# A change to a kernel

A Trainium2 kernel in raw Bass. Each change is traced through the code before it is run; then its result is given, and at the end why.

## The inputs

From the reference program:

~~~python
D_MODEL = 1024
BATCH = 1
SEQ = 512
DEPTH = 1
N_META = 16
BLOCK = 128
PAD = BLOCK - N_META
CHUNK = 64
HG_HEADS = D_MODEL // 128
HG_DK = 128
HG_DV = 128
HG_KDIM = HG_HEADS * HG_DK
HG_WIDTH = HG_HEADS * HG_DV
DA_HEADS = D_MODEL // 128
DA_D = 64
DA_WIDTH = DA_HEADS * 2 * DA_D
ROPE_DIM = DA_D // 4
ROPE_THETA = 500000.0
EPS = 1e-6
PROJ_SIZES = (HG_KDIM, HG_KDIM, HG_WIDTH, HG_WIDTH,
              DA_WIDTH, DA_WIDTH, DA_WIDTH, DA_WIDTH, D_MODEL, D_MODEL)
PROJ_WIDTH = sum(PROJ_SIZES)
kernel_name = "hgrn2_diffattn_gated_hybrid"
_drawn_inputs = setup_inputs
def setup_inputs(seed: int = 0) -> dict:
    key = jax.random.key(seed)
    ks = jax.random.split(key, 14)
    f32 = jnp.float32
    nrm = lambda k, shape, s: jax.random.normal(k, shape, f32) * s
    return {
        "x": nrm(ks[0], (BATCH, SEQ, D_MODEL), 1.0),
        "meta_tokens": nrm(ks[1], (N_META, D_MODEL), 1.0),
        "norm_g": 1.0 + nrm(ks[2], (DEPTH, D_MODEL), 0.02),
        "w_in": nrm(ks[3], (DEPTH, D_MODEL, PROJ_WIDTH), D_MODEL ** -0.5),
        "hg_lb_logits": nrm(ks[4], (DEPTH + 1, HG_KDIM), 0.5),
        "hg_norm_g": 1.0 + nrm(ks[5], (DEPTH, HG_DV), 0.02),
        "da_lambda": nrm(ks[6], (DEPTH, 4, DA_D), 0.1),
        "da_norm_g": 1.0 + nrm(ks[7], (DEPTH, 2 * DA_D), 0.02),
        "w_branch_a": nrm(ks[8], (DEPTH, HG_WIDTH, D_MODEL), HG_WIDTH ** -0.5),
        "w_branch_b": nrm(ks[9], (DEPTH, DA_WIDTH, D_MODEL), DA_WIDTH ** -0.5),
        "w_out": nrm(ks[10], (DEPTH, D_MODEL, D_MODEL), D_MODEL ** -0.5),
        "final_g": 1.0 + nrm(ks[11], (D_MODEL,), 0.02),
    }
def setup_inputs(seed=0):
    import zlib
    import numpy as np
    out = dict(_drawn_inputs(seed))
    spreads = {}
    factors = {'norm_g': 3.44, 'hg_norm_g': 8.0, 'da_norm_g': 8.0, 'final_g': 2.827}
    for name, (base, spread) in spreads.items():
        noise = np.random.default_rng([zlib.crc32(name.encode()), seed]).standard_normal(out[name].shape)
        drawn = base * np.exp(spread * noise) if base else spread * noise
        out[name] = __import__('jax').numpy.asarray(drawn.astype(out[name].dtype))
    for name, factor in factors.items():
        out[name] = (out[name] * factor).astype(out[name].dtype)
    return out
~~~

## The kernel

This version passes the check below. Parts that the changes do not touch are left out, as marked.

~~~python
from dataclasses import dataclass
import numpy as np
import concourse.bass as bass
from concourse import mybir
F32 = mybir.dt.float32
F32R = mybir.dt.float32r
BF16 = mybir.dt.bfloat16
U8 = mybir.dt.uint8
ALU = mybir.AluOpType
ACT = mybir.ActivationFunctionType
AX = mybir.AxisListType
P = 128
D = 1024
# ... lines 14 to 17 left out
HEADS = D // P
# ... lines 19 to 36 left out
SLOT_OF = (0, 2, 3, 1)
SETS = 2
UNITS = 4
PARTS = 7
PAIRS = ((HI, HZ), (AV, AZ), (HF, HQ), (AK, AQ))
PAIRS_A_HEAD = len(PAIRS)
PART_ORDER = (0, 1, 4, 5, 3, 6, 2)
T_ORDER = (1, 5, 2, 4)
BY_VECTOR = (0, 1, 5, 6)
BY_DMA = (3, 2, 4)
FIRST = 2 * UNITS
UNITS_END = FIRST + 2 * UNITS
GATES = KT - 2
HEAD_PAIRS = PAIRS_A_HEAD * HEADS - 2
ALL_PAIRS = HEAD_PAIRS + GATES
B0 = UNITS_END + PARTS * ALL_PAIRS + PART_ORDER.index(4) + 1
OPENED = 2 * UNITS
LOWS_OPENED = UNITS + 1
ORDER = [(d, 0) for d in range(4)] + [(d, 1) for d in range(4)] + [(d, j) for d in range(4, KT) for j in range(2)]
BRANCH_UNITS = len(ORDER)
ALL_UNITS = BRANCH_UNITS + 8
Y_BANKS = ((1, 0, 2, 3), (4, 5, 6, 7))
OUT_BANKS = ((1, 4, 0, 5), (2, 6, 3, 7))
SLOTS_FIRST = 8 * UNITS + 4 * PARTS - 2
SLOTS_A_HEAD = 2 * PARTS * PAIRS_A_HEAD
HG_STEPS = ["l1", "l2", "l4", "l8", "l16", "l32", "l64", "keys", "values", "sums", "out", "turn"]
AT_STEPS = ["s0", "s1", "values", "t0", "s2", "a0", "t1", "a1", "t2", "s3", "a2", "t3", "a3", "turn"]
HG, AT = len(HG_STEPS), len(AT_STEPS)
FIRST_HG_AT = dict(zip(HG_STEPS, (2, 6, 10, 14, 17, 20, 23, 27, 29, 31, 35, 51)))
FIRST_AT_AT = dict(zip(AT_STEPS, (16, 16, 28, 31, 32, 34, 34, 36, 37, 40, 43, 48, 50, 57)))
HG_AT = dict(zip(HG_STEPS, (2, 7, 11, 14, 18, 22, 25, 28, 30, 33, 35, 52)))
AT_AT = dict(zip(AT_STEPS, (26, 26, 28, 33, 33, 35, 35, 37, 37, 39, 42, 46, 48, 55)))
@dataclass(frozen=True)
class Pair:
    q: object
# ... lines 72 to 81 stand in the diff
    bias = np.zeros((P, SEQ), np.float32)
    bias[:, SEQ - P:] = np.where(k <= q, np.float32(0), np.float32(NEG))
    masks = np.zeros((P, len(LEVELS), 2, 2, P // 2), np.uint8)
    s = np.arange(P)[:, None]
    j = np.arange(P // 2)[None, :]
    for i, m in enumerate(LEVELS):
        for back in range(2):
            t = (j // m) * 2 * m + m * (1 - back) + j % m
            masks[:, i, back, :, :] = ((s // (2 * m) == t // (2 * m)) & ((s // m) % 2 == back))[:, None, :]
    half = ROPE_DIM // 2
    inv = np.float32(ROPE_THETA) ** (-np.arange(half, dtype=np.float32) * np.float32(2.0) / np.float32(ROPE_DIM))
    ang = np.arange(TOK, dtype=np.float32)[None, :] * inv.astype(np.float32)[:, None]
    cos, sin = np.cos(ang), np.sin(ang)
    rope = np.zeros((P, 2, TOK), np.float32)
    rope[:, 0, :] = 1.0
    for c in (0, DA_D):
        rope[c:c + half, 0], rope[c + half:c + ROPE_DIM, 0] = cos, cos
        rope[c:c + half, 1], rope[c + half:c + ROPE_DIM, 1] = -sin, sin
    return {"c_ident": ident, "c_bias": bias, "c_masks": masks, "c_rope": rope}
def build(nc, x, meta_tokens, norm_g, w_in, lb_logits, hg_norm_g, da_lambda, da_norm_g,
          w_branch_a, w_branch_b, w_out, final_g, c_ident, c_bias, c_masks, c_rope, out):
    x = x.rearrange("b s d -> (b s) d")
    out = out.rearrange("b s d -> (b s) d")
    def at(name, shape, dt, offset):
        size = int(np.prod(shape[1:])) * {BF16: 2, U8: 1}.get(dt, 4)
        return nc.alloc_sbuf_tensor_at(name, shape, dt, offset=offset), offset + (size + 31) // 32 * 32
    base = SCRATCH + 128
    uT_hi, o = at("uT_hi", [P, KT, TOK], F32R, base)
    uT_lo, o = at("uT_lo", [P, KT, TOK], F32R, o)
    t_hi, o = at("t_hi", [P, 4, KT // 2, SEQ // 2], F32R, o)
    t_raw, _ = at("t_raw", [P, 4, KT // 2, SEQ // 2], F32, o)
    t_lo, o = at("t_lo", [P, 4, KT // 2, SEQ // 2], F32R, o)
    w_raw, o = at("w_raw", [P, 2 * SETS, UNIT], F32, o)
    w_sum, o = at("w_sum", [P, SETS, BLK], F32, o)
    w_hi, o = at("w_hi", [P, UNIT_SLOTS, UNIT], F32R, o)
# ... lines 117 to 168 left out
    rows_in, o2 = at("rows_in", [2 * HEADS + 2, P], F32, o2)
# ... lines 170 to 184 left out
    lbt = cols(2 * HEADS + 2)
    f_mul, f_neg, f_add, e_0, e_1, e_m = (cols(HEADS) for _ in range(6))
# ... lines 187 to 208 left out
    pair_lo = {j: sem(f"pair_lo{j}") for j in range(PARTS)}
    part_neg = {j: sem(f"part_neg{j}") for j in BY_DMA}
# ... lines 211 to 217 left out
    part_added = {j: sem(f"part_added{j}") for j in BY_DMA}
# ... lines 219 to 222 left out
    t2_sum, t4_sum = sem("t2_sum"), sem("t4_sum")
    oahi_ready, oalo_ready = sem("oahi_ready"), sem("oalo_ready")
    v_pre, a_pre, g_pre, pe_pre = sem("v_pre"), sem("a_pre"), sem("g_pre"), sem("pe_pre")
    x_half = sem("x_half")
    u_ready_hi, u_ready_lo = sem("u_ready_hi"), sem("u_ready_lo")
    x_squared, x_ms, x_rstd, x_normed, x_turned = (sem(n) for n in (
        "x_squared", "x_ms", "x_rstd", "x_normed", "x_turned"))
    sec_taken = sem("sec_taken")
    dve_own = sem("dve_own")
    k_ready, lvl_ready, lvl_taken = sem("k_ready"), sem("lvl_ready"), sem("lvl_taken")
    hg_done, at_done = sem("hg_done"), sem("at_done")
    ktok_ready, va_ready, st_ready = sem("ktok_ready"), sem("va_ready"), sem("st_ready")
    vb_ready = sem("vb_ready")
    rotated, rothi_ready = sem("rotated"), sem("rothi_ready")
    o_squared, ms_ready, rstd_ready, on_ready, og_ready = (sem(n) for n in (
        "o_squared", "ms_ready", "rstd_ready", "on_ready", "og_ready"))
    rope_ready, gate_ready, th_ready = sem("rope_ready"), sem("gate_ready"), sem("th_ready")
    meta_scored, scores_seen = sem("meta_scored"), sem("scores_seen")
    nb_ready, exp_done, p_ready, pT_ready = sem("nb_ready"), sem("exp_done"), sem("p_ready"), sem("pT_ready")
    y_taken, m_sum, mhi_ready, mlo_ready = (sem(n) for n in ("y_taken", "m_sum", "mhi_ready", "mlo_ready"))
    o_done, o_taken, o_sq, o_half, o_gained, o_ms, o_rstd, y_left, y_right = (sem(n) for n in (
        "o_done", "o_taken", "o_sq", "o_half", "o_gained", "o_ms", "o_rstd", "y_left", "y_right"))
    def used(pr, j):
        return UNITS_END + PARTS * pr.q + PART_ORDER.index(j) + 1 + (PARTS if j == 4 else 0)
    def blk(a, i):
        return a[:, i // 2, i % 2 * BLK:(i % 2 + 1) * BLK]
    def part_at(a, j):
        return blk(a, PART_ORDER.index(j))
    def raw_at(r):
        return w_raw[:, r, :]
    def part_src(pr, j):
        a_1, a_2 = raw_at(2 * pr.set), raw_at(2 * pr.set + 1)
        return (a_1[:, 0:BLK], w_sum[:, pr.set, :], a_2[:, 0:BLK], a_1[:, BLK:], a_2[:, BLK:], a_1[:, 0:BLK],
                a_1[:, BLK:])[j]
    def sets_done(pr):
# ... lines 258 to 266 stand in the diff
        if free is not None:
            act.wait_ge(w_used, free)
        act.activation(w_hi[:, slot, :], raw_at(r), ACT.Copy).then_inc(hi_ready, 1)
        if negate:
            act.activation(w_lo[:, slot, :], raw_at(r), ACT.Copy, scale=-1.0).then_inc(unit_neg, 1)
    def unit_lo(eng, n, r, slot, ready):
        eng.wait_ge(hi_ready, n)
        eng.tensor_tensor(w_lo[:, slot, :], raw_at(r), w_hi[:, slot, :].bitcast(F32), ALU.subtract).then_inc(ready, 1)
    def part_hi(act, pr, *js):
        for j in js:
            if j == 5:
                act.wait_ge(sum2_made, pr.q + 1)
            elif j == 6:
                act.wait_ge(sum4_made, pr.q + 1)
            elif j == 1:
                act.wait_ge(s1_added[pr.set], sets_done(pr))
            elif j == 2:
                act.wait_ge(s3_added[pr.set], sets_done(pr))
            elif j == 4:
                act.wait_ge(late_loaded[pr.set], sets_done(pr))
            else:
# ... lines 288 to 294 stand in the diff
            dve.wait_ge(pair_hi[j], pr.q + 1)
            dve.tensor_tensor(part_at(w_lo, j), part_src(pr, j), part_at(w_hi, j).bitcast(F32), ALU.subtract) \
                .then_inc(pair_lo[j], 1)
    def sum_2(dve, pr):
        dve.wait_ge(s1_added[pr.set], sets_done(pr))
        dve.wait_ge(s3_added[pr.set], sets_done(pr))
        dve.wait_ge(*low_done(pr, 0))
        a_11 = raw_at(2 * pr.set)[:, 0:BLK]
        dve.tensor_tensor(a_11, w_sum[:, pr.set, :], a_11, ALU.add).then_inc(sum2_made, 1)
    def sum_4(dve, pr):
        dve.wait_ge(*low_done(pr, 3))
        dve.wait_ge(sum2_made, pr.q + 1)
        a_1 = raw_at(2 * pr.set)
        dve.tensor_tensor(a_1[:, BLK:], a_1[:, 0:BLK], a_1[:, BLK:], ALU.add).then_inc(sum4_made, 1)
    def walk(t, at_e, *dims):
        return bass.AP(t.tensor, t.offset + at_e, [list(t.ap[0])] + [list(d) for d in dims])
    HALF = SEQ // 2
    def backwards(a, k):
        return walk(a[:, k, :], META + HALF + P - 1, (P, CH // 2), (-1, P))
    def first_half(t, m):
        return walk(t, 0, (HALF + m, 2), (2 * m, HALF // (2 * m)), (1, m))
    def second_half(t, m):
        return walk(t, m, (HALF - m, 2), (2 * m, HALF // (2 * m)), (1, m))
    def hg(h, step):
        return HG * (h + 1) + HG_STEPS.index(step) + 1
    def atn(h, step):
        return AT * (h + 1) + AT_STEPS.index(step) + 1
    def s_from(b):
        return n_keys(0) if b == 1 else 0
    def n_keys(b):
        return META + (b + 1) * P
    def gates_at(d):
        if d == 0:
            return kk[:, META:TOK], walk(q_1[:, 0, :], 0, (1, SEQ))
        if d == 1:
# ... lines 330 to 332 left out
    with block:
        @block.sync
        def _(sp):
# ... lines 336 to 339 left out
            def load_pair(pr, before, h, cols):
                sp.wait_ge(pair_lo[6], before.q + 1)
# ... lines 342 to 362 left out
            def loads_of_head(h, last):
                for p in range(PAIRS_A_HEAD):
# ... lines 365 to 376 left out
            sp.dma_start(rows_in[0:2 * HEADS, :], lb_logits.rearrange("r (h p) -> (r h) p", p=P)) \
                .then_inc(rows_ready, 16)
            sp.dma_start(rows_in[2 * HEADS:2 * HEADS + 1, :], hg_norm_g).then_inc(rows_ready, 16)
            sp.dma_start(rows_in[2 * HEADS + 1:2 * HEADS + 2, :], da_norm_g).then_inc(rows_ready, 16)
# ... lines 381 to 404 left out
            with sp.Fori(0, HEADS - 2) as i:
                loads_of_head(i + 1, False)
            loads_of_head(HEADS - 1, True)
            for n in range(GATES):
                before = gate_pair(n - 2) if n >= 2 else pair_of(HEADS - 1, n + 2)
                load_pair(gate_pair(n), before, n + 2, (GA, GB))
            sp.dma_start(g_fin[:, :], final_g.rearrange("(a n) -> a n", a=1).to_broadcast([P, D])) \
                .then_inc(xres_loaded, 16)
            for u, (d, j) in enumerate(ORDER):
                if u < 4:
                    before = gate_pair(GATES - 2 + u // 2)
                    sp.wait_ge(pair_lo[6], before.q + 1)
# ... lines 417 to 426 left out
                    load(u % 4, w_out[4 * half + c:4 * half + c + 1, :, :])
                if half == 0:
                    for i in range(CH):
                        sp.dma_start(x_res[:, i, :], x[i * P:(i + 1) * P, :]).then_inc(xres_loaded, 16)
            for i in range(CH):
                sp.wait_ge(y_right, i + 1)
                sp.dma_start(out[i * P:(i + 1) * P, 512:], y_out[:, i, 512:]).then_inc(right_stored, 16)
            sp.wait_ge(left_stored, 16 * CH)
            sp.wait_ge(right_stored, 16 * CH)
        @block.gpsimd
        def _(pool):
            pool.memset(half_neg, -0.5).then_inc(g_pre, 1)
            for tail in (pT[:, CH, :], v_b[:, CH, :], v_a[:, CH, :], k_tok[:, CH - 1, :]):
                pool.memset(tail, 0.0).then_inc(g_pre, 1)
            pool.wait_ge(g_pre, 1)
            for n, i in enumerate(X_ORDER):
                m = P if i < CH else META
                pool.wait_ge(x_ms, n + 1)
                pool.tensor_tensor(rstd[0:m, i:i + 1], ms[0:m, i:i + 1], half_neg[0:m, 0:1], ALU.pow) \
                    .then_inc(x_rstd, 1)
            def add_unit(n, r, slot):
                pool.wait_ge(unit_neg, n + 1)
                pool.sem_inc(adds_begun, 1)
                pool.dma_start(w_lo[:, slot, :], raw_at(r), accum_op=ALU.add).then_inc(unit_added[n], 16)
            def add_s3(pr):
                r = 2 * pr.set
                pool.wait_ge(w_loaded[r], 16 * pr.loads)
                pool.wait_ge(w_loaded[r + 1], 16 * pr.loads)
                pool.sem_inc(adds_begun, 1)
                pool.dma_start(raw_at(r + 1)[:, 0:BLK], raw_at(r)[:, 0:BLK], accum_op=ALU.add) \
                    .then_inc(s3_added[pr.set], 16)
            def add_s1(pr):
                pool.wait_ge(base_loaded[pr.set], sets_done(pr))
                pool.wait_ge(late_loaded[pr.set], sets_done(pr))
                pool.sem_inc(adds_begun, 1)
# ... lines 462 to 468 stand in the diff
                pool.wait_ge(ms_ready, n)
                pool.tensor_tensor(rstd[:, 0:CH], ms[:, 0:CH], half_neg[:, 0:CH], ALU.pow).then_inc(rstd_ready, 1)
            def head(h):
                p_0, p_1_, p_2, p_3 = (pair_of(h, p) for p in range(PAIRS_A_HEAD))
                for pr, after, ahead in ((p_0, p_1_, p_2), (p_1_, p_2, p_3)):
                    add_part(pr, 4)
                    add_part(after, 3)
                    add_s3(ahead)
                    add_part(after, 2)
                    add_s1(ahead)
                second_half_of(h)
            def second_half_of(h):
                p_2, p_3, p_4, p_5 = (pair_of(h, 2), pair_of(h, 3), pair_of(h + 1, 0), pair_of(h + 1, 1))
                add_part(p_2, 4)
                rstd_pow(2 * h + 1)
                add_s3(p_4)
# ... lines 485 to 491 stand in the diff
                add_part(p_4, 2)
                add_s1(p_5)
            add_unit(0, 1, 1)
            add_unit(1, 2, 2)
            add_unit(2, 3, 3)
            p_2, p_3 = pair_of(0, 2), pair_of(0, 3)
            add_s3(p_2)
            add_s1(p_2)
            add_part(p_2, 3)
            add_s3(p_3)
            add_part(p_2, 2)
            add_s1(p_3)
# ... lines 504 to 515 stand in the diff
            pool.drain()
            for t in range(CH):
                pool.wait_ge(o_ms, t + 1)
                pool.tensor_tensor(rstd[:, t:t + 1], ms[:, t:t + 1], half_neg[:, 0:1], ALU.pow).then_inc(o_rstd, 1)
        @block.tensor
        def _(pe):
            def three(dst, w, rhs, start, stop):
                pe.matmul(dst, w[0], rhs[0], start=start, stop=False, skip_group_check=True)
                pe.matmul(dst, w[0], rhs[1], start=False, stop=False, skip_group_check=True)
                return pe.matmul(dst, w[1], rhs[0], start=False, stop=stop, skip_group_check=True)
            def turn_x(n):
                i = X_ORDER[n]
                if n == 0:
                    pe.wait_ge(x_half, 1)
                else:
                    pe.wait_ge(x_normed, n + 1)
                if i == CH:
                    pe.wait_ge(v_pre, 1)
                elif n > 2:
                    pe.wait_ge(u_ready_lo, n - 2)
                for k in range(KT):
                    if i == CH:
                        t = pe.transpose(bank(3)[:, k * META:(k + 1) * META], x_in[0:META, CH, k * P:(k + 1) * P],
                                         ident[0:META, 0:META])
                    else:
                        if (n, k) == (0, KT // 2):
                            pe.wait_ge(x_normed, 1)
                        t = pe.transpose(bank(4 + 2 * (i % 2) + k // 4)[:, (k % 4) * P:(k % 4 + 1) * P],
                                         x_in[:, i, k * P:(k + 1) * P], ident[:, :])
                t.then_inc(x_turned, 1)
            def recurrent_out(s, b):
                if s == 1:
                    t = bank(2)[:, b * HALF:(b + 1) * HALF]
                else:
                    t = ps[:, b, b * META:META + HALF]
# ... lines 551 to 585 left out
            def part(pr, j, half, meta):
                from_ = 0 if meta else META
                if half == 0:
                    pe.wait_ge(*low_done(pr, j))
                    if j == 0 and not (isinstance(pr.q, int) and pr.q == 0):
                        pe.wait_ge(c11_taken, pr.q)
                    elif j == 1 and not (isinstance(pr.q, int) and pr.q == 0):
# ... lines 593 to 615 left out
            def skipped(pr, j):
                if isinstance(pr.q, int) and (pr.q, j) == (0, 1):
                    return 1
                return PART_ORDER.index(4) if isinstance(pr.q, int) and (pr.q, j) == (ALL_PAIRS - 1, 4) else 0
# ... lines 620 to 642 left out
            pe.transpose(bank(3)[:, 256:256 + 2 * HEADS + 2], rows_in[:, :], ident[0:2 * HEADS + 2, 0:2 * HEADS + 2]) \
# ... lines 644 to 655 left out
            def level(h, e):
# ... lines 657 to 670 left out
                if e == 7:
                    if isinstance(h, int) and h == 0:
# ... lines 673 to 702 left out
            def outputs(h):
                pe.wait_ge(st_ready, h + 1)
                if not (isinstance(h, int) and h == 0):
# ... lines 706 to 768 left out
            def values_ready(h, branch):
                if isinstance(h, int) and h == 0:
# ... lines 771 to 813 left out
            def head(h, last):
                for t in range(SLOTS_A_HEAD):
# ... lines 816 to 819 left out
                    else:
                        pr = pair_of(h, p - 1) if p > 0 else pair_of(h - 1, PAIRS_A_HEAD - 1)
# ... lines 822 to 824 left out
            with pe.Fori(0, HEADS - 2) as i:
                head(i + 1, False)
            head(HEADS - 1, True)
            for n in range(GATES):
                if n == 0:
                    pe.wait_ge(og_ready, 2 * HEADS + 1)
                    pe.wait_ge(nb_ready, 4 * HEADS)
                for j in PART_ORDER:
                    for half in range(2):
                        if j != 4:
                            part(gate_pair(n), j, half, False)
                        elif n > 0:
                            part(gate_pair(n - 1), j, half, False)
                        else:
                            part(pair_of(HEADS - 1, PAIRS_A_HEAD - 1), j, half, False)
            for half in range(2):
                part(gate_pair(GATES - 1), 4, half, False)
# ... lines 842 to 884 left out
        def _(act):
# ... lines 886 to 977 left out
            def seed(pr, normed=None):
# ... lines 979 to 981 left out
                if not (isinstance(pr.q, int) and pr.q < 2):
# ... lines 983 to 1058 left out
                pr = pair_of(h, p)
                act.wait_ge(w_used, used(pr, 4))
                src = chain_of(pr)
                if p < 2:
                    act.wait_ge(og_ready, 2 * h + 1 + p)
                    act.activation((gate_a, gate_b)[p][:, 0:HALF], src, ACT.Copy).then_inc(c21_taken, 1)
                elif last:
                    gate_21(p - 2, pr)
                elif p == 2:
                    act.activation(q_1[:, 0:CH // 2, 0:P], src.rearrange("p (c t) -> p c t", t=P), ACT.Copy) \
                        .then_inc(c21_taken, 1)
                else:
                    act.activation(qT[:, 0:HALF], src, ACT.Copy).then_inc(c21_taken, 1)
            def tanh_z(h, branch):
                q = pair_of(h, branch).q
                act.wait_ge(c21_taken, q + 1)
                act.wait_ge(c22_out, q + 1)
                act.wait_ge(gate_ready, 2 * h + 2 + branch)
                act.activation(th_z[:, :], (gate_a, gate_b)[branch][:, :], ACT.Tanh, scale=0.5).then_inc(th_ready, 1)
            def keys_out(h):
                act.wait_ge(hg_done, hg(h, "keys"))
                act.activation(k_tok[:, 0:CH - 1, :].rearrange("p c d -> p (c d)"), bank(B_A)[:, 0:(CH - 1) * P],
                               ACT.Copy)
                act.activation(k_tok[0:META, CH - 1, :], bank(B_A)[0:META, (CH - 1) * P:], ACT.Copy) \
                    .then_inc(ktok_ready, 1)
            def k_rest(h):
                act.wait_ge(c12_out, pair_of(h, 2).q + 1)
                act.wait_ge(c11_taken, pair_of(h, 2).q + 1)
                act.activation(kk[:, META + HALF:], kk[:, META + HALF:], ACT.Tanh, scale=0.5).then_inc(k_tanh, 1)
                act.wait_ge(k_tanh, h + 2)
                f_of(h + 1)
            def first_head():
                p_2, p_3, p_4 = pair_of(0, 2), pair_of(0, 3), pair_of(1, 0)
                unit_hi(act, 2, 2, 2, FIRST, True)
                t_high(3, t4_sum, 2)
# ... lines 1094 to 1104 stand in the diff
                part_hi(act, p_2, 5)
                values_out(0, B_T, v_b, at_done, atn(0, "values"), vb_ready)
                values_out(0, B_A, v_a, hg_done, hg(0, "values"), va_ready)
                take_first(7)
                part_hi(act, p_2, 2)
                probs_out(0, 0)
                part_hi(act, p_2, 6)
                t_high(2, t3_sum, 3)
                seed(p_2)
                part_hi(act, p_3, 0)
                exps(0, 2)
                probs_out(0, 1)
                part_hi(act, p_2, 4)
                save_p1(p_2)
                square(0, 0, B_OUT, hg_done, hg(0, "out"))
                part_hi(act, p_3, 1)
                save_p50(p_2)
                probs_out(0, 2)
                part_hi(act, p_3, 5)
                c_11(0, 2, False)
                part_hi(act, p_3, 3)
                norm(0, 0, B_OUT)
                exps(0, 3)
                part_hi(act, p_3, 2)
                seed(p_3, 1)
                part_hi(act, p_4, 0)
                k_rest(0)
                probs_out(0, 3)
                part_hi(act, p_3, 6)
                save_p1(p_3)
                part_hi(act, p_3, 4)
                square(0, 1, B_A, at_done, atn(0, "a3"))
                save_p50(p_3)
                c_21(0, 2, False)
                part_hi(act, p_4, 1)
# ... lines 1140 to 1142 left out
            def head(h, last):
                p_0, p_1_, p_2, p_3 = (pair_of(h, p) for p in range(PAIRS_A_HEAD))
# ... lines 1145 to 1147 left out
                part_hi(act, p_1_, 0)
                save_p1(p_0)
                part_hi(act, p_0, 4)
                part_hi(act, p_1_, 1)
# ... lines 1152 to 1155 left out
                part_hi(act, p_1_, 3, 5, 2)
                seed(p_1_)
                part_hi(act, p_2, 0)
                save_p1(p_1_)
                part_hi(act, p_1_, 6, 4)
                c_21(h, 0, last)
                save_p50(p_1_)
# ... lines 1163 to 1198 left out
                part_hi(act, p_3, 6)
                probs_out(h, 3)
                part_hi(act, p_3, 4)
                part_hi(act, p_4, 1)
                c_21(h, 2, last)
                if last:
                    gate_rest(0, p_2)
                square(h, 1, B_A, at_done, atn(h, "a3"))
                save_p50(p_3)
                part_hi(act, p_4, 5)
                c_11(h, 3, last)
                part_hi(act, p_4, 3)
                norm(h, 1, B_A)
                part_hi(act, p_4, 2)
            first_head()
            with act.Fori(0, HEADS - 2) as i:
                head(i + 1, False)
            head(HEADS - 1, True)
            def branch_hi(u):
                raw = u % 4
                loads = gate_pair(GATES - 1).loads + 1 + u // 4
                if u < UNIT_SLOTS:
                    free = B0 if u == 3 else UNITS_END + PARTS * (ALL_PAIRS - 1) + min(2 * SLOT_OF[u] + 2, PARTS)
                else:
                    free = B0 + 2 * (u - UNIT_SLOTS) + 2
                unit_hi(act, raw, loads, SLOT_OF[raw], free)
            def split_hi(branch, e):
                hi, full = ((oa_hi, oa), (ob_hi, ob))[branch]
                act.activation(hi[:, 2 * e:2 * e + 2, :], full[:, 2 * e:2 * e + 2, :], ACT.Copy).then_inc(oahi_ready, 1)
            for n in range(GATES):
                pr = gate_pair(n)
                before = gate_pair(n - 1) if n > 0 else pair_of(HEADS - 1, 3)
                more = gate_pair(n + 1) if n + 1 < GATES else None
                seed(pr)
# ... lines 1233 to 1242 stand in the diff
                    part_hi(act, more, 5)
                gate_rest(n + 1, before)
                gate_11(n + 2, pr)
                if more:
                    part_hi(act, more, 3)
                    if n < 4:
                        act.wait_ge(og_ready, 2 * HEADS + 2)
                        split_hi(0, n)
                    part_hi(act, more, 2)
                else:
                    for u in range(3):
                        branch_hi(u)
            gate_21(KT - 1, gate_pair(GATES - 1))
            gate_rest(KT - 1, gate_pair(GATES - 1))
            branch_hi(3)
            for e in range(4):
                split_hi(1, e)
            def merge_hi(d):
                act.wait_ge(m_sum, d + 1)
                act.activation(m_hi[:, d, :], t_m[:, 0, :], ACT.Copy, scale=0.5).then_inc(mhi_ready, 1)
            for u, (d, j) in enumerate(ORDER):
                branch_hi(u + 4)
                if j == 1:
                    merge_hi(d)
            for u in range(BRANCH_UNITS + 4, ALL_UNITS):
                branch_hi(u)
            def square_out(j, t):
                act.wait_ge(o_taken, CH * j + t + 1)
                if j + t > 0:
                    act.wait_ge(o_sq, CH * j + t)
                act.activation(y_sq[:, :], y_out[:, t, 512 * j:512 * (j + 1)], ACT.Square,
                               accum_out=(ss, ss2)[j][:, t:t + 1]).then_inc(o_sq, 1)
            def finish_left(t):
                act.wait_ge(o_gained, t + 1)
# ... lines 1277 to 1287 left out
        def _(dve):
# ... lines 1289 to 1334 left out
            pre(dve.tensor_copy(lbt, bank(3)[:, 256:256 + 2 * HEADS + 2]))
# ... lines 1336 to 1348 left out
            pre(dve.tensor_tensor(e_m, lbt[:, 0:HEADS], lbt[:, HEADS:2 * HEADS], ALU.max))
            dve.wait_ge(v_pre, 4)
            pre(dve.tensor_tensor(e_0, lbt[:, 0:HEADS], e_m, ALU.subtract))
            pre(dve.tensor_tensor(e_1, lbt[:, HEADS:2 * HEADS], e_m, ALU.subtract))
            pre(dve.tensor_scalar(gain_a, lbt[:, 2 * HEADS:2 * HEADS + 1], 0.5, None, ALU.mult))
            pre(dve.tensor_scalar(gain_b, lbt[:, 2 * HEADS + 1:2 * HEADS + 2], 0.5 * (1.0 - LAM_INIT), None, ALU.mult))
# ... lines 1355 to 1389 left out
            def opening(h, mark, chain):
                if isinstance(h, int) and h == 0:
# ... lines 1392 to 1456 left out
            def head(h, last):
# ... lines 1458 to 1480 left out
                def c_12(p):
                    pr = pair_of(h, p)
                    if p == 0:
                        dve.wait_ge(hg_done, hg(h - 1, "values"))
                        dst = walk(vT_a[:, :], META + HALF + P - 1, (P, CH // 2), (-1, P))
                    elif p == 1:
                        dve.wait_ge(at_done, atn(h - 1, "t0"))
                        dst = vT_b[:, META + HALF:]
                    elif last:
                        dst = gates_at(p - 2)[0][:, HALF:]
                    elif p == 2:
                        dst = walk(kk[:, :], META + HALF + P - 1, (P, CH // 2), (-1, P))
                    else:
                        dst = kT[:, META + HALF:]
                    if p == 2:
                        dve.wait_ge(hg_done, hg(h, "keys"))
                    elif p == 3:
                        dve.wait_ge(at_done, atn(h, "s3"))
                    c12(pr, dst)
                def gate(branch):
# ... lines 1501 to 1503 left out
                    z = bank(2) if isinstance(h, int) and h == 0 else g
# ... lines 1505 to 1611 left out
                p_0, p_1_, p_2, p_3 = (pair_of(h, p) for p in range(PAIRS_A_HEAD))
# ... lines 1613 to 1634 left out
                def first():
# ... lines 1636 to 1654 left out
                    gate(0)
                    take_level(4)
                    masked(0)
                    masked(1)
                    next_level(16)
                    probs(0)
                    take_level(5)
                    next_level(32)
                    part_lo(dve, p_2, 0)
                    take_level(6)
                    part_lo(dve, p_2, 1)
                    next_level(64)
                    take_level(7)
                    probs(1)
                    sum_2(dve, p_2)
                    t3_hi()
                    part_lo(dve, p_2, 5)
                    t3_add()
                    sum_4(dve, p_2)
                    t3_take()
                    gate(1)
                    states()
                    masked(2)
                    part_lo(dve, p_2, 6)
                    t_low(2, 4)
                    part_lo(dve, p_3, 0)
                    probs(2)
                    t_low(3, 3)
                    norm_sum(0)
                    part_lo(dve, p_3, 1)
                    sum_2(dve, p_3)
                    part_lo(dve, p_3, 5)
                    masked(3)
                    c_12(2)
                    c_22(2)
                    probs(3)
# ... lines 1691 to 1696 stand in the diff
                    part_lo(dve, p_4, 1)
                    c_12(3)
                    sum_2(dve, p_4)
                    next_keys()
                    gated(1)
                    part_lo(dve, p_4, 5)
                def steady():
                    c_22(3, True)
                    sum_4(dve, p_0)
                    turn_pairs(kT[:, :], 0)
                    next_level(1)
                    part_lo(dve, p_0, 6)
                    add_pairs(kT[:, :]).then_inc(rotated, 1)
# ... lines 1710 to 1723 stand in the diff
                    next_level(8)
                    turn_pairs(qT[:, :], META)
                    sum_4(dve, p_1_)
                    take_level(4)
                    next_level(16)
                    part_lo(dve, p_1_, 6)
                    add_pairs(qT[:, :]).then_inc(rotated, 1)
                    take_level(5)
                    next_level(32)
                    part_lo(dve, p_2, 0)
                    rotated_lo(1).then_inc(rope_ready, 1)
                    take_level(6)
                    next_level(64)
                    part_lo(dve, p_2, 1)
                    take_level(7)
                    c_12(1)
                    c_22(1)
                    masked(0)
                    masked(1)
                    sum_2(dve, p_2)
                    gate(0)
                    sum_4(dve, p_2)
                    probs(0)
                    part_lo(dve, p_2, 5)
                    probs(1)
                    states()
                    masked(2)
                    part_lo(dve, p_2, 6)
                    part_lo(dve, p_3, 0)
                    sum_2(dve, p_3)
                    probs(2)
                    part_lo(dve, p_3, 1)
                    norm_sum(0)
                    part_lo(dve, p_3, 5)
                    gate(1)
                    c_12(2)
                    masked(3)
                    c_22(2)
                    probs(3)
                    sum_4(dve, p_3)
# ... lines 1764 to 1769 stand in the diff
                        opening(h + 1, mark, chain)
                    part_lo(dve, p_4, 5)
                    gated(0)
                    c_12(3)
                    if not last:
                        next_keys()
                    gated(1)
                if isinstance(h, int) and h == 0:
                    first()
                else:
                    steady()
                assert count[0] <= OWN, count
                if count[0] < OWN:
                    dve.sem_inc(dve_own, OWN - count[0])
            head(0, False)
            with dve.Fori(0, HEADS - 2) as i:
                head(i + 1, False)
            head(HEADS - 1, True)
            def branch_lo(u):
                unit_lo(dve, OPENED + u + 1, u % 4, SLOT_OF[u % 4], lo_ready)
            def split_lo(branch, e):
                lo, full, hi = ((oa_lo, oa, oa_hi), (ob_lo, ob, ob_hi))[branch]
                two = slice(2 * e, 2 * e + 2)
                dve.wait_ge(oahi_ready, 4 * branch + e + 1)
                dve.tensor_tensor(lo[:, two, :], full[:, two, :], hi[:, two, :].bitcast(F32), ALU.subtract) \
                    .then_inc(oalo_ready, 1)
            for n in range(GATES):
                pr = gate_pair(n)
                before = gate_pair(n - 1) if n > 0 else pair_of(HEADS - 1, 3)
                more = gate_pair(n + 1) if n + 1 < GATES else None
                c22(before, gates_at(n + 1)[1][:, HALF:])
                if n == 0:
                    sum_4(dve, pr)
# ... lines 1803 to 1822 stand in the diff
            for e in range(4):
                split_lo(1, e)
            def merge(d):
                if d > 0:
                    dve.wait_ge(mlo_ready, d)
                dve.wait_ge(g_tanh, d + 1)
                for b in range(2):
                    if b == 1:
                        dve.wait_ge(w_used, B0 + 2 * ORDER.index((d, 1)) + 2)
                    else:
                        dve.wait_ge(w_used, B0 + 2 * ORDER.index((d, 0)) + 2)
                    dve.scalar_tensor_tensor(t_m[:, b, :], gates_at(d)[b], 1.0, bank(Y_BANKS[b][d % 4]),
                                             ALU.add, ALU.mult).then_inc(y_taken, 1)
                dve.wait_ge(y_taken, 2 * d + 2)
                dve.tensor_tensor(t_m[:, 0, :], t_m[:, 0, :], t_m[:, 1, :], ALU.add).then_inc(m_sum, 1)
            def merge_lo(d):
                dve.wait_ge(mhi_ready, d + 1)
                dve.scalar_tensor_tensor(m_lo[:, d, :], t_m[:, 0, :], 0.5, m_hi[:, d, :].bitcast(F32),
                                         ALU.mult, ALU.subtract).then_inc(mlo_ready, 1)
            for u, (d, j) in enumerate(ORDER):
                branch_lo(u + 4)
                if j == 1:
                    merge(d)
                    merge_lo(d)
            for u in range(BRANCH_UNITS + 4, ALL_UNITS):
                branch_lo(u)
            dve.wait_ge(xres_loaded, 16 * (CH + 1))
            def add_x(j, t):
                if (j, t) == (0, CH - 1):
                    dve.wait_ge(w_used, B0 + 2 * (BRANCH_UNITS + 4))
                else:
                    dve.wait_ge(o_done, t + 1 if j == 0 else CH + t)
                dve.tensor_tensor(y_out[:, t, 512 * j:512 * (j + 1)], bank(OUT_BANKS[j][t]),
                                  x_res[:, t, 512 * j:512 * (j + 1)], ALU.add).then_inc(o_taken, 1)
            def gain_left(t):
# ... lines 1858 to 1899 left out
~~~

## The check

Each version is built for the chip and then run in the instruction-level simulator with its race detector on. The run must end, and the outputs must be finite and agree with the reference within bounds. A version can fail by a data race, a semaphore race, a deadlock, NaN or inf, wrong values, a read of memory that it has not written, or a refusal by the build. The simulator fills memory that was never written with NaN and refuses most reads of bytes that still belong to an earlier tile. The race detector takes semaphore waits and drains, with what follows from them, as order. Queue order serves between TensorE's matmuls and transposes, except in the row-tile case below; on another engine it does not order a compute instruction's write after an earlier compute instruction's read, whatever the distance. It also counts as data races, when nothing orders them, two engines on one PSUM bank and 32-partition quadrant, reads included; two matmuls from different row tiles of one tiling mode into one bank and quadrant; and two Pool instructions in which different Q7 cores both read or both write the same 16 partitions, the cores being counted from each operand's start partition. A wait on an engine's compute instruction covers its earlier compute instructions. Most reads of SBUF or PSUM bytes last written under another tensor's name are refused, padding included.

## Change 1, to the kernel above

~~~diff
--- before.py
+++ after.py
@@ -72,10 +72,15 @@
     set: int
     loads: object
     gate: int = 0
+    fours: object = 0
+    adds: object = 0
 def pair_of(h, p):
-    return Pair(PAIRS_A_HEAD * h - 2 + p, p % 2, 2 * h + 2 + p // 2)
+    q, loads = PAIRS_A_HEAD * h - 2 + p, 2 * h + 2 + p // 2
+    if p % PAIRS_A_HEAD == PAIRS_A_HEAD - 1:
+        return Pair(q, p % 2, loads, 0, h + 1 + p // PAIRS_A_HEAD)
+    return Pair(q, p % 2, loads, 0, 0, (PAIRS_A_HEAD - 1) * h + p - 1)
 def gate_pair(n):
-    return Pair(HEAD_PAIRS + n, n % 2, 2 * HEADS + 2 + n // 2, n)
+    return Pair(HEAD_PAIRS + n, n % 2, 2 * HEADS + 2 + n // 2, n, HEADS + n + 1)
 def constants():
     ident = np.eye(P, dtype=np.float32)
     q, k = np.arange(P)[:, None], np.arange(P)[None, :]
@@ -258,9 +263,14 @@
         return 16 * (pr.loads - 2)
     def chain_of(pr):
         return bank(B_CHAIN[pr.set])[:, 0:HALF]
+    def by_dma(pr, j):
+        no_four = isinstance(pr.fours, int) and pr.fours == 0
+        return j in BY_DMA and pr.gate == 0 and (j != 4 or no_four)
     def low_done(pr, j):
         if j in BY_VECTOR:
             return pair_lo[j], pr.q + 1
+        if j == 4:
+            return (part_added[j], 16 * pr.adds) if by_dma(pr, j) else (pair_lo[j], pr.fours)
         return (pair_lo[j], pr.gate) if pr.gate else (part_added[j], 16 * (pr.q + 1))
     def unit_hi(act, r, loads, slot, free, negate=False):
         act.wait_ge(w_loaded[r], 16 * loads)
@@ -288,7 +298,7 @@
                 act.wait_ge(w_loaded[2 * pr.set], 16 * pr.loads)
             act.wait_ge(w_used, used(pr, j) - PARTS)
             act.activation(part_at(w_hi, j), part_src(pr, j), ACT.Copy).then_inc(pair_hi[j], 1)
-            if j in BY_DMA and not pr.gate:
+            if by_dma(pr, j):
                 act.activation(part_at(w_lo, j), part_src(pr, j), ACT.Copy, scale=-1.0).then_inc(part_neg[j], 1)
     def part_lo(dve, pr, *js):
         for j in js:
@@ -462,7 +472,7 @@
                 pool.dma_start(w_sum[:, pr.set, :], raw_at(2 * pr.set + 1)[:, BLK:], accum_op=ALU.add) \
                     .then_inc(s1_added[pr.set], 16)
             def add_part(pr, j):
-                pool.wait_ge(part_neg[j], pr.q + 1)
+                pool.wait_ge(part_neg[j], pr.adds if j == 4 else pr.q + 1)
                 pool.sem_inc(adds_begun, 1)
                 pool.dma_start(part_at(w_lo, j), part_src(pr, j), accum_op=ALU.add).then_inc(part_added[j], 16)
             def rstd_pow(n):
@@ -485,7 +495,6 @@
                 add_part(p_3, 3)
                 add_s1(p_4)
                 add_part(p_3, 2)
-                add_part(p_3, 4)
                 rstd_pow(2 * h + 2)
                 add_part(p_4, 3)
                 add_s3(p_5)
@@ -504,12 +513,11 @@
             second_half_of(0)
             with pool.Fori(0, HEADS - 1) as i:
                 head(i + 1)
-            add_part(gate_pair(0), 4)
             for n in range(2, GATES):
                 add_s3(gate_pair(n))
                 add_s1(gate_pair(n))
             for j in BY_DMA:
-                pool.wait_ge(part_added[j], 16 * (HEAD_PAIRS + 1))
+                pool.wait_ge(part_added[j], 16 * (3 * HEADS - 2 if j == 4 else HEAD_PAIRS + 1))
             for r in range(SETS):
                 pool.wait_ge(s3_added[r], sets_done(gate_pair(GATES - SETS + r)))
                 pool.wait_ge(s1_added[r], sets_done(gate_pair(GATES - SETS + r)))
@@ -1094,11 +1102,12 @@
                 unit_hi(act, 3, 2, 3, 2, True)
                 rotated_hi(0, 0)
                 take_first(4)
-                part_hi(act, p_2, 0, 1)
+                part_hi(act, p_2, 0)
                 rotated_hi(0, 1)
                 take_first(5)
                 exps(0, 0)
                 exps(0, 1)
+                part_hi(act, p_2, 1)
                 take_first(6)
                 part_hi(act, p_2, 3)
                 keys_out(0)
@@ -1233,10 +1242,10 @@
                 part_hi(act, pr, 6)
                 if more:
                     part_hi(act, more, 0)
+                part_hi(act, pr, 4)
                 save_p1(pr)
                 if more:
                     part_hi(act, more, 1)
-                part_hi(act, pr, 4)
                 gate_21(n + 1, before)
                 save_p50(pr)
                 if more:
@@ -1691,6 +1700,7 @@
                     sum_4(dve, p_3)
                     part_lo(dve, p_4, 0)
                     part_lo(dve, p_3, 6)
+                    part_lo(dve, p_3, 4)
                     norm_sum(1)
                     gated(0)
                     opening(h + 1, mark, chain)
@@ -1710,14 +1720,14 @@
                     next_level(2, 0)
                     part_lo(dve, p_1_, 0, 1)
                     take_level(1)
-                    sum_2(dve, p_1_)
                     dve.wait_ge(lvl_taken, 7 * h + 1)
                     rotated_lo(0)
                     take_level(2)
                     q_given()
                     next_level(4)
+                    sum_2(dve, p_1_)
+                    c_12(0)
                     swap_pairs(qT[:, :])
-                    c_12(0)
                     c_22(0)
                     take_level(3)
                     part_lo(dve, p_1_, 5)
@@ -1764,6 +1774,7 @@
                     part_lo(dve, p_4, 0)
                     sum_2(dve, p_4)
                     part_lo(dve, p_3, 6)
+                    part_lo(dve, p_3, 4)
                     part_lo(dve, p_4, 1)
                     norm_sum(1)
                     if not last:
@@ -1803,20 +1814,19 @@
                 part_lo(dve, pr, 6)
                 if more:
                     part_lo(dve, more, 0)
+                part_lo(dve, pr, 4)
+                if 0 < n < 5:
+                    split_lo(0, n - 1)
+                if more:
                     sum_2(dve, more)
-                    part_lo(dve, more, 1)
-                if n > 0:
-                    part_lo(dve, pr, 4)
-                if more:
-                    part_lo(dve, more, 5, 3)
-                    sum_4(dve, more)
+                    part_lo(dve, more, 1, 5)
                 c12(pr, gates_at(n + 2)[0][:, HALF:])
                 if more:
+                    part_lo(dve, more, 3)
+                    sum_4(dve, more)
                     part_lo(dve, more, 2)
                 else:
                     branch_lo(0)
-                if n < 4:
-                    split_lo(0, n)
             c22(gate_pair(GATES - 1), gates_at(KT - 1)[1][:, HALF:])
             for u in range(1, UNIT_SLOTS):
                 branch_lo(u)
~~~

### Trace

1. Diff, in order.
 - `Pair` gains `fours` and `adds`; `pair_of` and `gate_pair` fill them.
 - New `by_dma`; `low_done` for j == 4 uses `part_added[4]` or `pair_lo[4]`.
 - `part_hi` writes the negated copy to `w_lo` only if `by_dma`.
 - Pool: `add_part` waits `part_neg[4]` at `pr.adds`; the adds of part 4 for `p_3` and `gate_pair(0)` go; the closing wait becomes 16*(3*HEADS-2).
 - ACT `first_head`: `part_hi(p_2, 1)` moves behind `exps(0, 1)`. ACT gates: `part_hi(pr, 4)` moves ahead of `save_p1(pr)`.
 - DVE: `part_lo(p_3, 4)` is added in `first` and `steady`; `sum_2(p_1_)` and `c_12(0)` move; the gate loop is reordered and `split_lo` runs one trip later.

2. Do the `adds` values match the increments? `pair_of(0,2)`: 0+2-1 = 1. `(1,0)`, `(1,1)`, `(1,2)`: 2, 3, 4. `(2,0)`: 5. `(7,2)`: 21+1 = 22. `part_neg[4]` is incremented once for each such pair in that order. Pool adds part 4 in `second_half_of(0)` for `p_2`, then three times a head: 1+3*7 = 22 = 3*8-2. The closing wait is 352, and 22*16 = 352. For j = 3 and 2, `16 * (HEAD_PAIRS + 1)` = 16*31 stands, with `gate_pair(0)` still added by DMA. The counts agree.

3. Do the `fours` values match? `(0,3)` gives 1, `(1,3)` gives 2, `(7,3)` gives 8, `gate_pair(0)` gives 9, `gate_pair(5)` gives 14. DVE increments `pair_lo[4]` once in `first`, once in each of seven `steady` heads (8), then once per gate trip (14). PE takes part 4 of the previous head through `pair_of(h - 1, 3)`, whose value is h, the number made by then. With a loop register, `fours` is no int, so `no_four` is False and DVE serves it; for the other pairs `fours` is the int 0. That works inside `Fori`.

4. Is `pair_of` called with p outside 0..3? For p = -2, `adds` is 3h-3 against the true 3h-2, and for p = 4 it is 3h+3 against 3h+2. Every printed call keeps p in range: `pair_of(h + 1, 0)`, `pair_of(h - 1, PAIRS_A_HEAD - 1)`, `pair_of(HEADS - 1, n + 2)`. The lines of `loads_of_head` that choose `before`, and those of `load_pair` that wait for part 4, are left out. This stays as residual risk, without a finding.

5. Memory of part 4 now made by DVE. `part_lo` waits `pair_hi[4]` at q+1, which `part_hi` increments for every pair. ACT has waited `late_loaded` and `w_used` at UNITS_END+7q+3, so part 4 of q-1 has been read by PE, and for `p_3` PE had waited `part_added[4]` for it. Thus the earlier DMA write of `w_lo`, its read and the DVE write are in a chain. The next negated copy by ACT waits `w_used` past PE's read of the DVE result. The operands are SBUF tensors over the same partitions, as in the other parts. No race here.

6. Can two DMAs be counted together on `part_added[4]`? The next negated copy needs `w_used` for the preceding part 4, which PE runs only after the full count. The Trainium skill's DMA page warns of two DMAs in flight on one semaphore; here they are one after another.

7. Does `part_lo(p_3, 4)` close a cycle in `first`? ACT: `part_hi(p_3, 6)`, `save_p1`, `part_hi(p_3, 4)`, `square(0, 1)`. The next DVE call, `norm_sum(1)`, already needs `square(0, 1)`, later on ACT. In `steady`, ACT issues `part_hi(p_3, 4)` before `part_hi(p_4, 1)`, and the next DVE call `part_lo(p_4, 1)` needs that one. PE must finish p_3's parts 0 and 1 and p_2's part 4, whose lows precede. Nothing new is demanded beyond the following wait.

8. First head, `part_hi(p_2, 1)` after `exps(0, 1)`. DVE runs `masked(0)`, `masked(1)` and `probs(0)` before `part_lo(p_2, 0)`, and `probs(1)` only after `part_lo(p_2, 1)`. Could `exps(0, 1)` need something later on DVE? `exps(0, 1)` stood before `take_first(6)` already, and the scores s0 and s1 run at slot 16. Part 1 of pair 0 is taken at slot 34, after t0 at 31. The body of `exps` is left out; in what is printed, its masked scores and the earlier probabilities precede.

9. `sum_2(p_1_)` later. ACT needs it at `part_hi(p_1_, 3, 5, 2)`. Between the old and new place DVE runs `rotated_lo(0)`, `take_level(2)`, `q_given`, `next_level(4)`. If the high half for `rotated_lo(0)` came after that ACT line, among the calls past `part_hi(p_1_, 6, 4)`, the old order would already block, as part 6 needs `sum_4(p_1_)`, later on DVE. So it precedes. PE needs l4 at slot 11, l8 at 14, and part 5 of p_1 at slot 20. `c_12(0)` writes `vT_a` and `swap_pairs` concerns qT; c_12 needs p_0's products up to slot 11, which do not need qT turned. Order holds.

10. Gate loop, trip n. ACT: 6 of pr, 0 of more, 4 of pr, `save_p1`, 1 of more, `gate_21`, `save_p50`, 5, `gate_rest`, `gate_11`, 3, split, 2. DVE: 6, 0, 4, split, `sum_2`, 1, 5, c12, 3, `sum_4`, 2. The hi and lo orders agree. `part_hi(pr, 4)` needs part 4 of the previous pair, made by DVE in trip n-1, or for n = 0 in the last `steady`. PE runs this third, after 0 and 1 of pr. Could it need `save_p1(pr)`? `gate_21` reads part 4 from `chain_of(before)`, the other set's bank; the body of `save_p1` is left out, and no printed line ties them.

11. c12(pr) now precedes `part_lo(more, 3)`. It needs pr's products, whose lows exist: 6 in this trip, 2 in the last. `sum_4(more)` still follows `part_lo(more, 3)` through `low_done(pr, 3)`, and `sum_2(more)` waits for part 0 and both adds before overwriting A11. `part_hi(more, 5)` waits `sum2_made`, which DVE gives before asking for 5. No loop.

12. `split_lo(0, n - 1)` for n = 1..4 waits `oahi_ready` at n; ACT gives these in trips 0..3. e = 0..3 are all made, before `split_lo(1, e)`, so the `oalo_ready` total stays 8.

13. `adds_begun` now gets fewer increments, one less a head and one less for the first gate pair. No printed line waits for it; the first removed increment comes in `second_half_of(0)`, so a wait in the opening would be untouched.

14. Weighing: all printed counts meet exactly and the moved calls keep their order. The riskiest new access is DVE's write of part 4 in `w_lo` for `p_3`, closed by `dve.wait_ge(pair_hi[j], pr.q + 1)` behind ACT's `w_used` wait. Residual risk is a hang or race in the unseen load waits. The forecast is a pass.

Verdict before the run: it passes the check (chance of passing: 77 in 100).

### Result

The version passed the check. It also gave the right result on a Trainium2 chip.

## Why change 1 passed

A near version deadlocked:

~~~text
DeadlockException: Deadlock detected!
simulate(): machine quiescent with 5 timeline(s) still parked — deadlock:
  Core 0: ACT waits for DVE, DVE waits for PL, PL waits for ACT.
  The program has branches, so an instruction said to be still to come may never run.
  Core 0: ACT is stuck at I-4149 (RegisterAlu, just before kernel.py:300): sum4_made (Sem121) is 3 and must be >= 4. DVE I-5423 (TensorTensor, kernel.py:318) adds 1 on each pass of its loop, and DVE is stuck in that loop at I-5559; 13 more instructions would add to it.
[cut]
~~~

From that version to this one:

~~~diff
--- before.py
+++ after.py
@@ -473,5 +473,5 @@
                     .then_inc(s1_added[pr.set], 16)
             def add_part(pr, j):
-                pool.wait_ge(part_neg[j], pr.q + 1)
+                pool.wait_ge(part_neg[j], pr.adds if j == 4 else pr.q + 1)
                 pool.sem_inc(adds_begun, 1)
                 pool.dma_start(part_at(w_lo, j), part_src(pr, j), accum_op=ALU.add).then_inc(part_added[j], 16)
~~~

The change makes `part_neg[4]` advance only for pairs that pass `by_dma`, so its count no longer follows `pr.q`. The line that keeps Pool in step is `pool.wait_ge(part_neg[j], pr.adds if j == 4 else pr.q + 1)`.

The near version waited for `pr.q + 1`. For `pair_of(0, 2)` both give 1. For `pair_of(1, 0)`, q is 2, so it asked for 3, while ACT has made 2 increments once that pair's copy is out; `adds` is 2. The third comes from `part_hi(act, p_1_, 6, 4)`, part 4 of `pair_of(1, 1)`, after part 6. Part 6 waits `sum4_made` at q + 1 = 4, the wait the message prints for ACT.

`sum_4(dve, p_1_)` first waits `low_done(pr, 3)`, which is `part_added[3]` at 64. That add is `add_part(after, 3)`, queued on Pool behind the stuck `add_part(pr, 4)`. This gives the message's circle: ACT on DVE, DVE on Pool, Pool on ACT. The message is cut before naming the DVE and Pool waits, so those two are likely, from the code.

The rule comes from the code: a wait must count the increments its producer still makes. The message confirms the hang.

The trace in hindsight. The forecast was right. Step 2 decided it: it ran `adds` as 1, 2, 3, 4, 5 up to 22 against the increments of `part_neg[4]` and found them equal, though it did not work out what `pr.q + 1` would do.

Step 11 is false for the first gate trip: "6 in this trip, 2 in the last". For n = 0, part 2 of `gate_pair(0)` has `gate == 0`, so its low half comes from Pool's `add_part(p_4, 2)`, not from a DVE trip.

Steps 4, 7, 8, 9 and 10 rested partly on left-out lines: the load waits, the bodies of `norm_sum`, `exps` and `save_p1`, and the place of the rotated high half. The pass settles the doubts about a hang or race in the simulator.

To carry over. When a change takes some items out of the stream that increments a semaphore, recount every wait target on it by the remaining producers. Run the first item after a gap, and follow what is queued behind that wait.
